# Gate-building phase reworked: one matmul per token over paired high/low one-hots, with the work split across Pool, ScalarE and VectorE

A Trainium2 kernel in raw Bass, reviewed for correctness before it was run.

## The reference

~~~python
import jax, jax.numpy as jnp
from jax import lax
import numpy as np
D_MODEL = 1024
BATCH = 1
SEQ = 512
DEPTH = 1
PLE_DIM = 256
ATTN_HEADS = 8
ATTN_HEAD_DIM = 64
ATTN_WIDTH = ATTN_HEADS * ATTN_HEAD_DIM
Q_BLOCK = 128
CONV_WIDTH = ATTN_WIDTH
CONV_K = 3
N_BRANCH = 2
PEER_HEADS = 8
PEER_NKEYS = 128
PEER_N_EXPERTS = PEER_NKEYS * PEER_NKEYS
PEER_QDIM = 256
PEER_HALF = PEER_QDIM // 2
PEER_TOPK = 16
TOKEN_CHUNK = 128
EPS = 1e-6
IN_SIZES = [ATTN_WIDTH, ATTN_WIDTH, ATTN_WIDTH, ATTN_HEADS,
            CONV_WIDTH, CONV_WIDTH, CONV_WIDTH, D_MODEL, D_MODEL]
IN_TOTAL = sum(IN_SIZES)
IN_SPLITS = np.cumsum(IN_SIZES)[:-1].tolist()
kernel_name = "fox_shortconv_peer_hybrid"
def rmsnorm(x, g):
    xf = x.astype(jnp.float32)
    y = xf * lax.rsqrt(jnp.mean(xf * xf, axis=-1, keepdims=True) + EPS) * g.astype(jnp.float32)
    return y.astype(x.dtype)
def forgetting_attention(q, k, v, f_logit):
    B, S, H, Dh = q.shape
    nb = S // Q_BLOCK
    log_f = jax.nn.log_sigmoid(f_logit.astype(jnp.float32))
    c = jnp.cumsum(log_f, axis=1).transpose(0, 2, 1)
    qb = q.reshape(B, nb, Q_BLOCK, H, Dh).transpose(1, 0, 3, 2, 4)
    cqb = c.reshape(B, H, nb, Q_BLOCK).transpose(2, 0, 1, 3)
    kt = k.transpose(0, 2, 1, 3)
    vt = v.transpose(0, 2, 1, 3)
    k_pos = jnp.arange(S)
    scale = ATTN_HEAD_DIM ** -0.5
    def block(args):
        qi, cqi, i = args
        logits = (jnp.einsum('bhqd,bhkd->bhqk', qi, kt).astype(jnp.float32) * scale
                  + cqi[..., :, None] - c[:, :, None, :])
        q_pos = i * Q_BLOCK + jnp.arange(Q_BLOCK)
        mask = k_pos[None, :] <= q_pos[:, None]
        logits = jnp.where(mask, logits, -jnp.inf)
        w = jax.nn.softmax(logits, axis=-1)
        return jnp.einsum('bhqk,bhkd->bhqd', w.astype(vt.dtype), vt)
    out = lax.map(block, (qb, cqb, jnp.arange(nb)))
    return out.transpose(1, 0, 3, 2, 4).reshape(B, S, H * Dh)
def causal_depthwise_conv(z, w):
    C = z.shape[-1]
    return lax.conv_general_dilated(
        z, w[:, None, :].astype(z.dtype), window_strides=(1,),
        padding=[(CONV_K - 1, 0)], dimension_numbers=('NWC', 'WIO', 'NWC'),
        feature_group_count=C)
def peer(h, w_q, k1, k2, u, v):
    B, S, D = h.shape
    q = jnp.einsum('bsd,dhe->bshe', h, w_q)
    s1 = jnp.einsum('bshe,hne->bshn', q[..., :PEER_HALF], k1).astype(jnp.float32)
    s2 = jnp.einsum('bshe,hne->bshn', q[..., PEER_HALF:], k2).astype(jnp.float32)
    v1, i1 = lax.top_k(s1, PEER_TOPK)
    v2, i2 = lax.top_k(s2, PEER_TOPK)
    cand_s = (v1[..., :, None] + v2[..., None, :]).reshape(B, S, PEER_HEADS, PEER_TOPK * PEER_TOPK)
    cand_i = (i1[..., :, None] * PEER_NKEYS + i2[..., None, :]).reshape(B, S, PEER_HEADS, PEER_TOPK * PEER_TOPK)
    top_s, top_j = lax.top_k(cand_s, PEER_TOPK)
    ids = jnp.take_along_axis(cand_i, top_j, axis=-1)
    gates = jax.nn.softmax(top_s, axis=-1)
    T = B * S
    nc = T // TOKEN_CHUNK
    hf = h.reshape(nc, TOKEN_CHUNK, D)
    idf = ids.reshape(nc, TOKEN_CHUNK, PEER_HEADS, PEER_TOPK)
    gf = gates.reshape(nc, TOKEN_CHUNK, PEER_HEADS, PEER_TOPK)
    def chunk(args):
        hc, ic, gc = args
        u_sel = u[ic]
        act = jax.nn.gelu(jnp.einsum('td,thkd->thk', hc, u_sel), approximate=False)
        wgt = gc.astype(hc.dtype) * act
        return jnp.einsum('thk,thkd->td', wgt, v[ic])
    return lax.map(chunk, (hf, idf, gf)).reshape(B, S, D)
def setup_inputs(seed: int = 0) -> dict:
    key = jax.random.key(seed)
    ks = jax.random.split(key, 20)
    D = D_MODEL
    f32 = jnp.float32
    nrm = lambda k, shape, s: jax.random.normal(k, shape, f32) * s
    return {
        "x": nrm(ks[0], (BATCH, SEQ, D), 1.0),
        "p": nrm(ks[1], (DEPTH, BATCH, SEQ, PLE_DIM), 1.0),
        "g_mix": 1.0 + nrm(ks[2], (DEPTH, D), 0.02),
        "w_in": nrm(ks[3], (DEPTH, D, IN_TOTAL), D ** -0.5),
        "b_f": jax.random.uniform(ks[4], (DEPTH, ATTN_HEADS), f32, 1.0, 6.0),
        "conv_w": nrm(ks[5], (DEPTH, CONV_K, CONV_WIDTH), CONV_K ** -0.5),
        "w_branch": nrm(ks[6], (DEPTH, N_BRANCH, ATTN_WIDTH, D), ATTN_WIDTH ** -0.5),
        "w_out": nrm(ks[7], (DEPTH, D, D), D ** -0.5),
        "g_ffn": 1.0 + nrm(ks[8], (DEPTH, D), 0.02),
        "w_peer_q": nrm(ks[9], (DEPTH, D, PEER_HEADS, PEER_QDIM), D ** -0.5),
        "peer_k1": nrm(ks[10], (DEPTH, PEER_HEADS, PEER_NKEYS, PEER_HALF), PEER_HALF ** -0.5),
        "peer_k2": nrm(ks[11], (DEPTH, PEER_HEADS, PEER_NKEYS, PEER_HALF), PEER_HALF ** -0.5),
        "peer_u": nrm(ks[12], (DEPTH, PEER_N_EXPERTS, D), D ** -0.5),
        "peer_v": nrm(ks[13], (DEPTH, PEER_N_EXPERTS, D), PEER_HEADS ** -0.5),
        "g_ple": 1.0 + nrm(ks[14], (DEPTH, D), 0.02),
        "w_ple_gate": nrm(ks[15], (DEPTH, D, D), D ** -0.5),
        "w_ple_proj": nrm(ks[16], (DEPTH, PLE_DIM, D), PLE_DIM ** -0.5),
        "g_final": 1.0 + nrm(ks[17], (D,), 0.02),
    }
def reference(x, p, g_mix, w_in, b_f, conv_w, w_branch, w_out, g_ffn, w_peer_q,
              peer_k1, peer_k2, peer_u, peer_v, g_ple, w_ple_gate, w_ple_proj, g_final):
    B, S, D = x.shape
    for i in range(DEPTH):
        h = rmsnorm(x, g_mix[i])
        proj = h @ w_in[i]
        q, k, v, f_logit, gb, gc_in, xc, g_attn, g_conv = jnp.split(proj, IN_SPLITS, axis=-1)
        attn = forgetting_attention(
            q.reshape(B, S, ATTN_HEADS, ATTN_HEAD_DIM),
            k.reshape(B, S, ATTN_HEADS, ATTN_HEAD_DIM),
            v.reshape(B, S, ATTN_HEADS, ATTN_HEAD_DIM),
            f_logit + b_f[i])
        conv = gb * causal_depthwise_conv(gc_in * xc, conv_w[i])
        branches = jnp.stack([attn, conv], axis=0)
        y_br = jnp.einsum('nbsc,ncd->nbsd', branches, w_branch[i])
        gates = jax.nn.sigmoid(jnp.stack([g_attn, g_conv], axis=0))
        merged = jnp.sum(gates * y_br, axis=0)
        x = x + merged @ w_out[i]
        x = x + peer(rmsnorm(x, g_ffn[i]), w_peer_q[i], peer_k1[i], peer_k2[i], peer_u[i], peer_v[i])
        ple_gate = jax.nn.sigmoid(rmsnorm(x, g_ple[i]) @ w_ple_gate[i])
        x = x + ple_gate * (p[i] @ w_ple_proj[i])
    return rmsnorm(x, g_final)
_drawn_inputs = setup_inputs
def setup_inputs(seed=0):
    import zlib
    import numpy as np
    out = dict(_drawn_inputs(seed))
    spreads = {}
    factors = {'g_ple': 42.925, 'g_final': 8.249}
    for name, (base, spread) in spreads.items():
        noise = np.random.default_rng([zlib.crc32(name.encode()), seed]).standard_normal(out[name].shape)
        drawn = base * np.exp(spread * noise) if base else spread * noise
        out[name] = __import__('jax').numpy.asarray(drawn.astype(out[name].dtype))
    for name, factor in factors.items():
        out[name] = (out[name] * factor).astype(out[name].dtype)
    return out
~~~

## The kernel before

This version passed the check below.

Parts that the change does not touch are left out, as marked.

~~~python
from contextlib import ExitStack
import concourse.bass as bass
from concourse import mybir
F32 = mybir.dt.float32
F32R = mybir.dt.float32r
BF16 = mybir.dt.bfloat16
U32 = mybir.dt.uint32
ALU = mybir.AluOpType
ACT = mybir.ActivationFunctionType
AX = mybir.AxisListType
P = 128
T = 512
TT = T // P
D = 1024
DC = D // P
HEADS = 8
PAIRS = HEADS // 2
HD = 64
CW = 512
CC = CW // P
TAPS = 3
PH = 8
NK = 128
TOPK = 16
HK = PH * TOPK
CAND = TOPK * TOPK
PLE = 256
EPS = 1e-6
MASKED = -3.0e38
UW = 1024
U_V = 0
U_MIX = U_V + 4
N_MIX = 5 * PAIRS
U_MERGE = U_MIX + N_MIX
N_MERGE = 3 * DC
U_OUT = U_MERGE + N_MERGE
U_PQ = U_OUT + DC
N_PQ = 2 * PH
U_DENSE = U_PQ + N_PQ
GB = 4
GROUPS = NK // GB
ROUTE_U = 32
GATE_U = 16
EARLY = (ROUTE_U + GATE_U * TT) // GB
U_GATE = U_DENSE + ROUTE_U
U_S0 = U_GATE + GATE_U * TT
U_V0 = U_S0 + GB
U_SV = U_V0 + GB * EARLY
U_PLE = U_DENSE + 2 * NK
N_UNITS = U_PLE + DC + 2
RAW = 4
SL = 8
MIX = ["q", "k"]
for _i in range(PAIRS):
    MIX += ["C", "x"] + (["q", "k"] if _i < PAIRS - 1 else []) + ["B"]
PAIR_CHUNKS = [36, 36, 40, 32]
def pair_share(pair, s):
    start, n = sum(PAIR_CHUNKS[:pair]), PAIR_CHUNKS[pair]
    return range(start + n * s // (2 * TT), start + n * (s + 1) // (2 * TT))
GT = 32
CH = T // GT
HB = 8
QUAD = 4
EXP_AT = (7, 13, 18, 23)
CHOSEN_AT = (9, 15, 21, 28)
def peer_block_kernel(nc, xT, pT, stream, w_f, b_f, conv_w, gains, keysT, gate_dram, gelu_dram, outT):
    ctx = ExitStack()
    with ctx:
        def sb(name, shape, dt, where=ctx):
            return where.enter_context(nc.sbuf_tensor(name, shape, dt))
        def sem(name):
            return ctx.enter_context(nc.semaphore(name))
        x = sb("x", [P, DC, T], F32)
        hh = sb("hh", [P, DC, T], F32R)
        hl = sb("hl", [P, DC, T], F32R)
        raw = sb("raw", [P, RAW, UW], F32)
        wh = sb("wh", [P, SL, UW], F32R)
        wl = sb("wl", [P, SL, UW], F32R)
        ones = sb("ones", [P, P], F32)
        mean_w = sb("mean_w", [P, 1], F32)
        eps = sb("eps", [P, 1], F32)
        factor = sb("factor", [P, TT], F32)
        ident = sb("ident", [P, P], F32)
        iota_nk = sb("iota_nk", [P, NK], F32)
        iota_k = sb("iota_k", [P, TOPK], BF16)
        gain = sb("gain", [P, 4, DC], F32)
# ... lines 87 to 128 left out
        hf1 = gout[:, 2:4, :]
        i1T = sb("i1T", [P, T], F32, rt)
        i2T = sb("i2T", [P, T], F32, rt)
        gT = sb("gT", [P, T], F32, rt)
        gT_h = sb("gT_h", [P, T], F32R, rt)
        gT_l = sb("gT_l", [P, T], F32R, rt)
        rs = ExitStack()
        keys = sb("keys", [P, N_PQ, NK], F32, rs)
        qT = hf1
        scores = sb("scores", [P, 2, TT, NK], F32, rs)
        cand = sb("cand", [P, PH, TOPK, TOPK], F32, rs)
        v12 = sb("v12", [P, TT, N_PQ, TOPK], F32, rs)
        i12 = sb("i12", [P, TT, N_PQ, TOPK], U32, rs)
        i12b = sb("i12b", [P, N_PQ, TOPK], BF16, rs)
        top = sb("top", [P, PH, TOPK], F32, rs)
        topj = sb("topj", [P, PH, TOPK], U32, rs)
        rank = sb("rank", [P, 2, HK], U32, rs)
        rankb = sb("rankb", [P, 2, HK], BF16, rs)
        onehot = sb("onehot", [P, HK, TOPK], BF16, rs)
        gsum = sb("gsum", [P, 2, PH], F32, rs)
        chosen = sb("chosen", [P, 2, 3, HK], F32, rs)
        rs.close()
        gs = ExitStack()
        hot = sb("hot", [P, 2, 3, HB, NK], F32R, gs)
        stage = sb("stage", [P, 2, NK, GT], F32, gs)
        gs.close()
        rt.close()
        ex = ExitStack()
        gate = sb("gate", [P, 2, CH, GB, GT], F32, ex)
        gelu_in = sb("gelu_in", [P, 2, GB, T], F32, ex)
        wt = sb("wt", [P, 2, T], F32, ex)
        act_h = sb("act_h", [P, 2, GB, T], F32R, ex)
        act_l = sb("act_l", [P, 2, GB, T], F32R, ex)
        ex.close()
        pl = ExitStack()
        sq2 = sb("sq2", [P, 2, T], F32, pl)
        hf2 = sb("hf2", [P, 2, T], F32, pl)
        pt = sb("pt", [P, 2, T], F32, pl)
        pt_h = sb("pt_h", [P, 2, T], F32R, pl)
# ... lines 168 to 172 left out
        psum = [ctx.enter_context(nc.psum_tensor(f"bank{b}", [P, T], F32)) for b in range(8)]
# ... lines 174 to 210 left out
        pair_out = sem("pair_out")
        sig_done = sem("sig_done")
        mg_out = sem("mg_out")
        mh_ready = sem("mh_ready")
        ml_ready = sem("ml_ready")
        wo_out = sem("wo_out")
        pq_out = sem("pq_out")
        sc_ready = sem("sc_ready")
        sc_out = sem("sc_out")
        top_ready = sem("top_ready")
        gexp = sem("gexp")
        chosen_ready = sem("chosen_ready")
        chT_ready = sem("chT_ready")
        chT_out = sem("chT_out")
        hot_ready = sem("hot_ready")
        sc_used = sem("sc_used")
        hot_own = sem("hot_own")
        quad_done = sem("quad_done")
        quad_out = sem("quad_out")
        stage_out = [sem(f"stage_out{i}") for i in range(2)]
        gelu_out = [sem(f"gelu_out{i}") for i in range(4)]
        early_done = sem("early_done")
        gelu_back = [sem(f"gelu_back{i}") for i in range(2)]
        gate_in = [sem(f"gate_in{i}") for i in range(2)]
        gelu_done = sem("gelu_done")
        wcopy = sem("wcopy")
        rows_ready = sem("rows_ready")
        wf_split = sem("wf_split")
        w_done = sem("w_done")
        wsplit = sem("wsplit")
        o_ready = sem("o_ready")
        o_out = sem("o_out")
# ... lines 243 to 259 left out
        def _(sp):
# ... lines 261 to 266 left out
            with sp.Fori(1, N_UNITS // SL) as i:
                for u in range(SL):
                    sp.wait_ge(lo_done, SL * i + (u - RAW + 1))
                    sp.dma_start(raw[:, u % RAW, :],
                                 stream[bass.ds(SL * i + u, 1)].rearrange("o p w -> p (o w)")).then_inc(raw_in[u % RAW], 16)
            for n in range(N_UNITS // SL * SL, N_UNITS):
                sp.wait_ge(lo_done, n - RAW + 1)
# ... lines 274 to 279 left out
        def _(pool):
            nc.gpsimd.memset(mean_w[:], 1.0 / D).then_inc(consts, 1)
            nc.gpsimd.memset(ones[:], 1.0).then_inc(consts, 1)
            nc.gpsimd.memset(eps[:], EPS).then_inc(consts, 1)
            nc.gpsimd.memset(ident[:], 0.0).then_inc(consts, 1)
            nc.gpsimd.memset(tri[:], 1.0).then_inc(consts, 1)
            nc.gpsimd.memset(mask[:], 0.0).then_inc(consts, 1)
            pool.wait_ge(consts, 6)
            nc.gpsimd.affine_select(out=ident[:], in_=ident[:], compare_op=ALU.not_equal, fill=1.0, base=0,
                                    pattern=[[-1, P]], channel_multiplier=1).then_inc(consts2, 1)
            nc.gpsimd.affine_select(out=tri[:], in_=tri[:], compare_op=ALU.is_ge, fill=0.0, base=0,
                                    pattern=[[1, T]], channel_multiplier=-1).then_inc(consts2, 1)
            nc.gpsimd.affine_select(out=mask[:], in_=mask[:], compare_op=ALU.is_ge, fill=MASKED, base=0,
                                    pattern=[[-1, P]], channel_multiplier=1).then_inc(consts2, 1)
            nc.gpsimd.iota(iota_nk[:], pattern=[[1, NK]], base=0, channel_multiplier=0,
                           allow_small_or_imprecise_dtypes=True).then_inc(consts2, 1)
            nc.gpsimd.iota(iota_k[:], pattern=[[1, TOPK]], base=0, channel_multiplier=0,
                           allow_small_or_imprecise_dtypes=True).then_inc(consts2, 1)
            def low(u, unit):
                pool.wait_ge(hi_done, unit + 1)
                nc.gpsimd.tensor_tensor(wl[:, u, :], raw[:, u % RAW, :], wh[:, u, :].bitcast(F32),
                                        ALU.subtract).then_inc(lo_done, 1)
            for u in range(SL):
                low(u, u)
            with pool.Fori(1, N_UNITS // SL) as i:
                for u in range(SL):
                    low(u, SL * i + u)
            for n in range(N_UNITS // SL * SL, N_UNITS):
                low(n % SL, n)
        @block.tensor
        def _(pe):
            def three(out, ah, al, bh, bl, start, stop):
                nc.tensor.matmul(out, ah, bh, start=start, stop=False)
                nc.tensor.matmul(out, ah, bl, start=False, stop=False)
                return nc.tensor.matmul(out, al, bh, start=False, stop=stop)
            def w(part, n, c):
                return part[:, n % SL, c * P:(c + 1) * P]
            def project(n, bank, c0=0, c1=DC):
                for c in range(c0, c1):
                    if c == 0:
                        pe.wait_ge(lo_done, n + 1)
                    last = three(psum[bank][:], w(wh, n, c), w(wl, n, c), hh[:, c, :], hl[:, c, :], c == 0, c == DC - 1)
                if c1 == DC:
                    last.then_inc(unit_used, 1)
                return last
            def project_pair(n, bank, chunks_ready, before):
                pe.wait_ge(lo_done, n + 2)
                for c in range(DC):
# ... lines 328 to 389 left out
            for pair in range(PAIRS):
                for s in range(2 * TT):
# ... lines 392 to 398 left out
                    if s == 0:
                        pe.wait_ge(aug_in[pair % 2], 64 * (pair // 2 + 1))
                        wait_mix_out(pe, 5 * pair if pair else 1)
                    if g >= 2:
                        pe.wait_ge(exp_done, g - 1)
                    nc.tensor.matmul(psum[3 + g % 2][:, 0:(qi + 1) * P], qa[rows(e), pair % 2, e, qi * P:(qi + 1) * P],
                                     ka[rows(e), pair % 2, e, 0:(qi + 1) * P], start=True, stop=True).then_inc(logits_ready, 1)
                    if g >= 2:
                        transposes(g - 2)
# ... lines 408 to 460 left out
            score(N_PQ - 1)
            def block_scores(slot, lo_needed, bank, c0=0, c1=DC):
                for c in range(c0, c1):
                    if c == 0:
                        pe.wait_ge(lo_done, lo_needed)
                    cols = slice(c * P, (c + 1) * P)
                    last = three(psum[bank][:], wh[:, slot, cols], wl[:, slot, cols], hh[:, c, :], hl[:, c, :],
                                 c == 0, c == DC - 1)
                if c1 == DC:
                    last.then_inc(unit_used, 1)
            def chosen_transposed(tt):
                for k in range(3):
                    pe.wait_ge(chosen_ready, 3 * tt + k + 1)
                    nc.tensor.transpose(psum[4 + k][:, tt * P:(tt + 1) * P], chosen[:, tt % 2, k, :], ident[:]).then_inc(chT_ready, 1)
            pe.wait_ge(sc_out, N_PQ)
            for u in range(ROUTE_U):
                for tt in range(TT):
                    if CHOSEN_AT[tt] == u:
                        chosen_transposed(tt)
                if u < 2:
                    pe.wait_ge(pq_out, N_PQ)
                else:
                    pe.wait_ge(early_done, u - 1)
                block_scores(u % SL, U_DENSE + u + 1, u % 2)
            for tt in range(TT):
                if CHOSEN_AT[tt] == ROUTE_U:
                    chosen_transposed(tt)
            quads, share = P // QUAD, GATE_U * DC * QUAD // P
            def gates_of(i, first):
                for q in range(quads):
                    if not (first and q < 4):
                        pe.wait_ge(quad_out, quads * i + (q - 3))
                    batch = q * QUAD // HB
                    pe.wait_ge(hot_ready, P // HB * i + (batch + 1))
                    u, c0 = q * share // DC, q * share % DC
                    if c0 == 0:
                        pe.wait_ge(early_done, GATE_U * i + (ROUTE_U + u - 1))
                        pe.wait_ge(lo_done, U_GATE + GATE_U * i + (u + 1))
                    slot = (U_GATE + u) % SL
                    for n in range(3 * share):
                        c, which = c0 + n // 3, n % 3
                        cols = slice(c * P, (c + 1) * P)
                        last = nc.tensor.matmul(psum[u % 2][:], (wl if which == 2 else wh)[:, slot, cols],
                                                (hl if which == 1 else hh)[:, c, :],
                                                start=c == 0 and which == 0, stop=c == DC - 1 and which == 2)
                        if n < 2 * QUAD:
                            k, part = n // 2, n % 2
                            tok = q * QUAD % HB + k
                            small = nc.tensor.matmul(psum[2 + q % 4][:, k * NK:(k + 1) * NK], hot[:, batch % 2, 0, tok, :],
                                                     hot[:, batch % 2, 1 + part, tok, :], start=part == 0, stop=part == 1)
                            if n == 2 * QUAD - 1:
                                small.then_inc(quad_done, 1)
                    if c0 + share == DC:
                        last.then_inc(unit_used, 1)
            pe.wait_ge(chT_out, 3)
            gates_of(0, True)
            with pe.Fori(1, TT) as i:
                gates_of(i, False)
            def scores_of(first_slot, unit0, blocks_before):
                for j in range(GB):
                    if blocks_before is not None:
                        pe.wait_ge(w_done, blocks_before + (j + 1))
                    block_scores(first_slot + j, unit0 + (j + 1), j)
            def values_of(first_slot, unit0, parity, blocks, outs_before):
                pe.wait_ge(lo_done, unit0 + GB)
                pe.wait_ge(wsplit, blocks)
                for dc in range(DC):
                    if outs_before is not None or dc >= 4:
                        pe.wait_ge(o_out, (0 if outs_before is None else outs_before) + (dc - 3))
                    for j in range(GB):
                        last = three(psum[4 + dc % 4][:], wh[:, first_slot + j, dc * P:(dc + 1) * P],
# ... lines 532 to 535 left out
                    if dc < DC - 1:
                        last.then_inc(o_ready, 1)
            pe.wait_ge(quad_out, T // QUAD)
            pe.wait_ge(early_done, GB * EARLY)
            scores_of(U_S0 % SL, U_S0, None)
# ... lines 541 to 554 left out
            values_of((U_PLE - GB) % SL, U_PLE - GB, (GROUPS - 1) % 2, NK, DC * (GROUPS - 1))
            pe.wait_ge(w_done, NK)
            pe.wait_ge(pp_split, 4)
            for half in range(2):
# ... lines 559 to 577 left out
        def _(act):
            for dst, src in ((gain, gains), (wf, w_f), (bfb, b_f), (convw, conv_w)):
                act.dma_start(dst[:], src).then_inc(const_in, 16)
            def high(n, turn=None):
                act.wait_ge(raw_in[n % RAW], 16 * (n // RAW + 1) if turn is None else turn)
                nc.scalar.activation(wh[:, n % SL, :], raw[:, n % RAW, :], ACT.Copy).then_inc(hi_done, 1)
            def next_high(n, i=None):
                if i is None:
# ... lines 586 to 599 left out
            def norm(k, hfb, highs=()):
                root(k)
                for c in range(DC):
                    act.wait_ge(hf_ready, DC * k + c + 1)
                    nc.scalar.activation(hh[:, c, :], hfb[:, c % 2, :], ACT.Copy).then_inc(hh_ready, 1)
                    for after, n in highs:
                        if after == c:
# ... lines 607 to 634 left out
            def mix_out(m):
# ... lines 636 to 638 left out
                if kind == "C":
                    if pair >= 1:
                        act.wait_ge(mix_dve, 2 * pair - 1)
                    nc.scalar.activation(c_in, psum[m % 3][:], ACT.Copy).then_inc(mix_act, 1)
                    return
                dst = qa if kind == "q" else ka
# ... lines 645 to 659 left out
            def probs_out(g):
# ... lines 661 to 663 left out
                qi = g % TT
                nc.scalar.activation(probsT[:, 0:(qi + 1) * P], psum[5][:, 0:(qi + 1) * P], ACT.Copy).then_inc(pT_out, 1)
            for pair in range(PAIRS):
                for s in range(2 * TT):
# ... lines 668 to 687 left out
            for dc in range(DC):
                b = 4 * (dc % 2)
                for k, buf in enumerate((sig_a, sig_c)):
# ... lines 691 to 693 left out
                    elif dc == 0:
                        act.wait_ge(pv_done, 2 * TT * PAIRS)
                        act.wait_ge(mix_dve, by_dve(len(MIX)))
                    nc.scalar.activation(buf[:, dc % 2, :], psum[b + k][:], ACT.Sigmoid).then_inc(sig_done, 1)
                    next_high(U_MERGE + 3 * dc + k)
                next_high(U_MERGE + 3 * dc + 2)
            for c in range(DC):
                if c == 0:
                    act.wait_ge(unit_used, U_OUT)
                act.wait_ge(mg_out, c + 1)
                nc.scalar.activation(hh[:, c, :], merged[:, c, :], ACT.Copy).then_inc(mh_ready, 1)
            act.dma_start(keys[:], keysT).then_inc(keys_in, 16)
            for c in range(DC):
# ... lines 707 to 710 left out
            def score_out(n):
# ... lines 712 to 714 left out
                nc.scalar.activation(scores[:, n % 2], psum[2 + n % 2][:].rearrange("p (t n) -> p t n", t=TT),
                                     ACT.Copy).then_inc(sc_out, 1)
            for n in range(N_PQ):
                act.wait_ge(unit_used, U_PQ + n + 1)
                if n >= 2:
                    act.wait_ge(sc_ready, n - 1)
                nc.scalar.activation(qT[:, n % 2, :], psum[n % 2][:], ACT.Copy).then_inc(pq_out, 1)
                next_high(U_PQ + n)
                if n >= 1:
                    score_out(n - 1)
            score_out(N_PQ - 1)
            def early_gelu(bank, buf, used, before):
                act.wait_ge(unit_used, used)
                if before is not None:
                    act.wait_ge(gelu_out[buf], before)
                nc.scalar.activation(gout[:, buf, :], psum[bank][:], ACT.Gelu).then_inc(early_done, 1)
            def store_gelu(buf, done, block):
                act.wait_ge(early_done, done)
                act.dma_start(gelu_dram[block], gout[:, buf, :]).then_inc(gelu_out[buf], 16)
            for u in range(ROUTE_U):
                for tt in range(TT):
                    if EXP_AT[tt] == u:
                        act.wait_ge(top_ready, tt + 1)
                        nc.scalar.activation(top[:], top[:], ACT.Exp).then_inc(gexp, 1)
                early_gelu(u % 2, u % 4, U_DENSE + u + 1, 16 * (u // 4) if u >= 4 else None)
                next_high(U_DENSE + u)
                store_gelu(u % 4, u + 1, u)
            quads = P // QUAD
            def gates_of(i, first):
                for q in range(quads):
                    chunk, k = divmod(q, GT // QUAD)
                    act.wait_ge(quad_done, quads * i + (q + 1))
                    if k == 0 and not (first and chunk < 2):
                        act.wait_ge(stage_out[chunk % 2], 32 * i + 16 * (chunk // 2))
                    nc.scalar.activation(stage[:, chunk % 2, :, QUAD * k:QUAD * (k + 1)].rearrange("p a t -> p t a"),
                                         psum[2 + q % 4][:].rearrange("p (t a) -> p t a", t=QUAD), ACT.Copy).then_inc(quad_out, 1)
                    if q % (quads // GATE_U) == quads // GATE_U - 1:
                        u = q // (quads // GATE_U)
                        early_gelu(u % 2, u % 4, U_GATE + GATE_U * i + (u + 1),
                                   16 * (ROUTE_U // 4) + 16 * (GATE_U // 4) * i + 16 * (u // 4))
                        if first:
                            next_high(U_GATE + u)
                        else:
                            next_high(U_GATE + u, (GATE_U, i))
                        store_gelu(u % 4, GATE_U * i + (ROUTE_U + u + 1),
                                   ROUTE_U + u if first else bass.ds(GATE_U * i + (ROUTE_U + u), 1))
                    if k == GT // QUAD - 1:
                        act.wait_ge(quad_out, quads * i + (q + 1))
                        dst = gate_dram[chunk] if first else gate_dram[bass.ds((P // GT) * i + chunk, 1)].rearrange("o b a t -> (o b) a t")
                        act.dma_start(dst, stage[:, chunk % 2]).then_inc(stage_out[chunk % 2], 16)
            gates_of(0, True)
            with act.Fori(1, TT) as i:
                gates_of(i, False)
            for par in range(2):
                act.wait_ge(stage_out[par], 16 * (CH // 2))
            for buf in range(4):
                act.wait_ge(gelu_out[buf], 16 * (GB * EARLY // 4))
            def load_gates(parity, blocks):
                act.dma_start(gate[:, parity], gate_dram[:, :, blocks, :].rearrange("c b a t -> b c a t")).then_inc(gate_in[parity], 16)
            def load_gelus(parity, blocks):
                act.dma_start(gelu_in[:, parity], gelu_dram[blocks].rearrange("a b t -> b a t")).then_inc(gelu_back[parity], 16)
            def gelus(unit0, i=None):
                for j in range(GB):
                    act.wait_ge(unit_used, unit0 + (j + 1) if i is None else 16 * i + (unit0 + (j + 1)))
                    nc.scalar.activation(psum[j][:], psum[j][:], ACT.Gelu).then_inc(gelu_done, 1)
                    next_high(unit0 + j, None if i is None else (16, i))
            def highs_after(unit0, i=None):
                for j in range(GB):
                    next_high(unit0 + j, None if i is None else (16, i))
            for g in range(2):
                load_gates(g, slice(GB * g, GB * g + GB))
# ... lines 786 to 813 left out
            for g in (GROUPS - 2, GROUPS - 1):
# ... lines 815 to 819 left out
                highs_after(unit0 + GB)
            act.wait_ge(w_done, NK)
            act.dma_start(pt[:], pT).then_inc(p_in, 16)
            for c in range(DC):
# ... lines 824 to 841 left out
        def _(dve):
# ... lines 843 to 849 left out
            def add_square(k, sqb, c):
# ... lines 851 to 853 left out
                else:
                    dve.wait_ge(sq_used, DC * k + c)
                    nc.vector.tensor_tensor(rstd[:], rstd[:], sqb[:, c % 2, :], ALU.add).then_inc(sq_used, 1)
            def norm(k, hfb):
                dve.wait_ge(std_ready, k + 1)
                link(nc.vector.reciprocal(factor[:], factor[:]))
                for tt in range(TT):
                    nc.vector.tensor_scalar(rstd[:, tt * P:(tt + 1) * P], ident[:], factor[:, tt:tt + 1], None,
                                            ALU.mult).then_inc(diag_ready, 1)
                dve.wait_ge(row_ready, k + 1)
                if k == 3:
                    for c in range(DC):
                        nc.vector.scalar_tensor_tensor(out=outb[:, c, :], in0=x[:, c, :], scalar=gain[:, k, c:c + 1],
                                                       in1=psum[7][:], op0=ALU.mult, op1=ALU.mult).then_inc(out_ready, 1)
                    return
                for c in range(DC + 1):
                    if c < DC:
                        if c >= 2:
                            dve.wait_ge(h_ready, DC * k + c - 1)
                        nc.vector.scalar_tensor_tensor(out=hfb[:, c % 2, :], in0=x[:, c, :], scalar=gain[:, k, c:c + 1],
                                                       in1=psum[7][:], op0=ALU.mult, op1=ALU.mult).then_inc(hf_ready, 1)
                    if c >= 1:
                        dve.wait_ge(hf_ready, DC * k + c)
# ... lines 877 to 903 left out
            nc.vector.tensor_copy(cum[:], psum[5][0:HEADS, :]).then_inc(cum_out, 1)
            nc.vector.tensor_scalar(ncum[:], psum[5][0:HEADS, :], -1.0, None, ALU.mult).then_inc(cum_out, 1)
            def mix_out(m):
                kind, pair = MIX[m], (m - 2) // 5
                dve.wait_ge(unit_used, U_MIX + m + 1)
                if kind == "x":
                    dve.wait_ge(mix_act, by_act(m))
                    nc.vector.tensor_tensor(z[:, TAPS - 1:], psum[m % 3][:], c_in, ALU.mult).then_inc(mix_dve, 1)
                    dve.wait_ge(mix_dve, by_dve(m) + 1)
                    link(nc.vector.tensor_scalar(cv, z[:, 2:2 + T], convw[:, 2, pair:pair + 1], None, ALU.mult))
# ... lines 914 to 916 left out
                    return
                nc.vector.tensor_tensor(cv, psum[m % 3][:], cv, ALU.mult).then_inc(mix_dve, 1)
                dve.wait_ge(mix_dve, by_dve(m) + 1)
                link(nc.vector.tensor_copy(conv_h[:, pair, :], cv))
# ... lines 921 to 927 left out
            for pair in range(PAIRS):
                for s in range(2 * TT):
# ... lines 930 to 939 left out
                    nc.vector.tensor_reduce(nmax[:, g % 3:g % 3 + 1], bank[:, 0:(qi + 1) * P], AX.X, ALU.max,
                                            negate=True).then_inc(max_ready, 1)
                    dve.wait_ge(exp_done, g + 1)
                    link(nc.vector.reciprocal(rsum[:, g % 3:g % 3 + 1], rsum[:, g % 3:g % 3 + 1]))
                    row = probs[g % 3][:, 0:(qi + 1) * P]
                    nc.vector.tensor_scalar(row, row, rsum[:, g % 3:g % 3 + 1], None, ALU.mult).then_inc(probs_ready, 1)
                    if pair >= 1 and s == 3:
                        pair_done(pair - 1)
            pair_done(PAIRS - 1)
            for dc in range(DC):
# ... lines 950 to 953 left out
                link(nc.vector.tensor_tensor(sig_c[:, dc % 2, :], psum[b + 3][:], sig_c[:, dc % 2, :], ALU.mult))
                nc.vector.tensor_tensor(merged[:, dc, :], sig_a[:, dc % 2, :], sig_c[:, dc % 2, :], ALU.add).then_inc(mg_out, 1)
            for c in range(DC):
                dve.wait_ge(mg_out, c + 1)
                dve.wait_ge(mh_ready, c + 1)
                nc.vector.tensor_tensor(hl[:, c, :], merged[:, c, :], hh[:, c, :].bitcast(F32), ALU.subtract).then_inc(ml_ready, 1)
            for dc in range(DC):
                dve.wait_ge(unit_used, U_OUT + dc + 1)
                nc.vector.tensor_tensor(x[:, dc, :], psum[dc % 4][:], x[:, dc, :], ALU.add).then_inc(wo_out, 1)
                if dc >= 1:
                    add_square(1, sq1, dc - 1)
# ... lines 965 to 985 left out
            for tt in range(TT):
# ... lines 987 to 1001 left out
                for side in range(2):
                    if side == 0 and tt >= 2:
                        dve.wait_ge(chT_ready, 3 * (tt - 1))
                    elif side == 1:
                        dve.wait_ge(chosen_ready, 3 * tt + 1)
                    link(nc.vector.tensor_tensor(onehot[:], rankb[:, side, :].unsqueeze(2).to_broadcast([P, HK, TOPK]),
                                                 iota_k[:].unsqueeze(1).to_broadcast([P, HK, TOPK]), ALU.is_equal))
                    hot4 = onehot[:].rearrange("p (h k) r -> p h k r", h=PH)
                    link(nc.vector.tensor_tensor(hot4, hot4, ii[:, :, side, :].unsqueeze(2).to_broadcast([P, PH, TOPK, TOPK]),
                                                 ALU.mult))
                    nc.vector.tensor_reduce(chosen[:, tt % 2, side, :], onehot[:], AX.X, ALU.add).then_inc(chosen_ready, 1)
                dve.wait_ge(gexp, tt + 1)
                link(nc.vector.tensor_reduce(gsum[:, 0, :], top[:], AX.X, ALU.add))
                link(nc.vector.reciprocal(gsum[:, 0, :], gsum[:, 0, :]))
                nc.vector.tensor_tensor(chosen[:, tt % 2, 2, :].rearrange("p (h k) -> p h k", h=PH), top[:],
                                        gsum[:, 0, :].unsqueeze(2).to_broadcast([P, PH, TOPK]),
                                        ALU.mult).then_inc(chosen_ready, 1)
            dve.wait_ge(chT_ready, 3 * TT)
            nc.vector.tensor_copy(i1T[:], psum[4][:]).then_inc(chT_out, 1)
            nc.vector.tensor_copy(i2T[:], psum[5][:]).then_inc(chT_out, 1)
            nc.vector.tensor_copy(gT[:], psum[6][:]).then_inc(chT_out, 1)
            dve.wait_ge(chT_out, 3)
            link(nc.vector.tensor_copy(gT_h[:], gT[:]))
            link(nc.vector.tensor_tensor(gT_l[:], gT[:], gT_h[:].bitcast(F32), ALU.subtract))
            def one_hots(buf, batch, first):
                if not first:
                    dve.wait_ge(quad_done, HB // QUAD * batch - HB // QUAD)
                at = slice(HB * batch, HB * batch + HB) if first else bass.ds(HB * batch, HB)
                keys_b = iota_nk[:].unsqueeze(1).to_broadcast([P, HB, NK])
                first_key = hot[:, buf, 2].bitcast(F32)
                nc.vector.tensor_tensor(hot[:, buf, 2], keys_b, i1T[:, at].unsqueeze(2).to_broadcast([P, HB, NK]),
                                        ALU.is_equal).then_inc(hot_own, 1)
                nc.vector.tensor_tensor(hot[:, buf, 0], keys_b, i2T[:, at].unsqueeze(2).to_broadcast([P, HB, NK]), ALU.is_equal)
                dve.wait_ge(hot_own, 2 * batch + 1)
                nc.vector.tensor_tensor(hot[:, buf, 1], first_key,
                                        gT_h[:, at].bitcast(F32).unsqueeze(2).to_broadcast([P, HB, NK]), ALU.mult).then_inc(hot_own, 1)
                dve.wait_ge(hot_own, 2 * batch + 2)
                nc.vector.tensor_tensor(hot[:, buf, 2], first_key,
                                        gT_l[:, at].bitcast(F32).unsqueeze(2).to_broadcast([P, HB, NK]), ALU.mult).then_inc(hot_ready, 1)
            for k in range(2):
                one_hots(k, k, True)
            with dve.Fori(1, T // HB // 2) as i:
                for k in range(2):
                    one_hots(k, 2 * i + k, False)
            def weigh(parity, blocks, gate_turn, early_turn, buffer_free):
                for j in range(GB):
                    if early_turn is None:
                        dve.wait_ge(gelu_done, blocks + (j + 1 - GB * EARLY))
                        gelu = psum[j][:]
                    else:
                        gelu = gelu_in[:, parity, j, :]
                    if j == 0:
                        dve.wait_ge(gate_in[parity], gate_turn)
                        if early_turn is not None:
                            dve.wait_ge(gelu_back[parity], early_turn)
                        if buffer_free is not None:
                            dve.wait_ge(unit_used, buffer_free)
                    nc.vector.tensor_tensor(wt[:, j % 2, :].rearrange("p (c t) -> p c t", c=CH),
                                            gelu.rearrange("p (c t) -> p c t", c=CH), gate[:, parity, :, j, :],
                                            ALU.mult).then_inc(w_done, 1)
                    dve.wait_ge(w_done, blocks + (j + 1))
                    nc.vector.tensor_copy(act_h[:, parity, j, :], wt[:, j % 2, :]).then_inc(wcopy, 1)
                    dve.wait_ge(wcopy, blocks + (j + 1))
                    nc.vector.tensor_tensor(act_l[:, parity, j, :], wt[:, j % 2, :], act_h[:, parity, j, :].bitcast(F32),
                                            ALU.subtract).then_inc(wsplit, 1)
            def add_values(outs, unit0, squares=False):
                for dc in range(DC):
                    if dc < DC - 1:
                        dve.wait_ge(o_ready, outs + (dc + 1))
                    else:
                        dve.wait_ge(unit_used, unit0 + GB)
                    nc.vector.tensor_tensor(x[:, dc, :], psum[4 + dc % 4][:], x[:, dc, :], ALU.add).then_inc(o_out, 1)
                    if squares and dc >= 1:
                        add_square(2, sq2, dc - 1)
            SENT = DC - 1
# ... lines 1077 to 1103 left out
            for dc in range(DC):
                dve.wait_ge(ple_sig, dc + 1)
                link(nc.vector.tensor_tensor(upd[:, dc % 2, :], psum[2 + dc % 4][:], sg[:, dc % 2, :], ALU.mult))
                nc.vector.tensor_tensor(x[:, dc, :], x[:, dc, :], upd[:, dc % 2, :], ALU.add).then_inc(ple_out, 1)
                if dc >= 1:
                    add_square(3, sq2, dc - 1)
# ... lines 1110 to 1142 left out
def kernel(**inputs):
# ... lines 1144 to 1161 left out
    args = {n: nc.dram_tensor(n, v.shape, mybir.dt.from_np(v.dtype), kind="ExternalInput").ap() for n, v in arrays.items()}
    gate_dram = nc.dram_tensor("gate_dram", (CH, P, NK, GT), F32, kind="Internal").ap()
    gelu_dram = nc.dram_tensor("gelu_dram", (GB * EARLY, P, T), F32, kind="Internal").ap()
    outT = nc.dram_tensor("outT", (DC, P, T), F32, kind="ExternalOutput").ap()
# ... lines 1166 to 1169 left out
~~~

## The change

The gate matrices are built from four-token quads in a ring of four one-hot buffers. One matmul per token produces the high-part and low-part products side by side, instead of two accumulating matmuls. Pool takes over the low-gate multiply, between its weight splits. ScalarE copies the high halves from PSUM into `stage` and VectorE adds the low halves, so VectorE has less one-hot work and PE issues fewer small matmuls.

~~~diff
--- before.py
+++ after.py
@@ -58,10 +58,12 @@
     start, n = sum(PAIR_CHUNKS[:pair]), PAIR_CHUNKS[pair]
     return range(start + n * s // (2 * TT), start + n * (s + 1) // (2 * TT))
 GT = 32
 CH = T // GT
-HB = 8
 QUAD = 4
+QUADS = P // QUAD
+HOTS = 4
+LATER = [(QUADS - q - 1) % 3 for q in range(3)]
 EXP_AT = (7, 13, 18, 23)
 CHOSEN_AT = (9, 15, 21, 28)
 def peer_block_kernel(nc, xT, pT, stream, w_f, b_f, conv_w, gains, keysT, gate_dram, gelu_dram, outT):
     ctx = ExitStack()
@@ -148,9 +150,10 @@
         gsum = sb("gsum", [P, 2, PH], F32, rs)
         chosen = sb("chosen", [P, 2, 3, HK], F32, rs)
         rs.close()
         gs = ExitStack()
-        hot = sb("hot", [P, 2, 3, HB, NK], F32R, gs)
+        hot2 = sb("hot2", [P, HOTS, QUAD, NK], F32R, gs)
+        hot1 = sb("hot1", [P, HOTS, QUAD, 2, NK], F32R, gs)
         stage = sb("stage", [P, 2, NK, GT], F32, gs)
         gs.close()
         rt.close()
         ex = ExitStack()
@@ -222,10 +225,12 @@
         chosen_ready = sem("chosen_ready")
         chT_ready = sem("chT_ready")
         chT_out = sem("chT_out")
         hot_ready = sem("hot_ready")
+        equal_ready = sem("equal_ready")
+        high_out = sem("high_out")
+        high_ready = sem("high_ready")
         sc_used = sem("sc_used")
-        hot_own = sem("hot_own")
         quad_done = sem("quad_done")
         quad_out = sem("quad_out")
         stage_out = [sem(f"stage_out{i}") for i in range(2)]
         gelu_out = [sem(f"gelu_out{i}") for i in range(4)]
@@ -298,11 +303,25 @@
             def low(u, unit):
                 pool.wait_ge(hi_done, unit + 1)
                 nc.gpsimd.tensor_tensor(wl[:, u, :], raw[:, u % RAW, :], wh[:, u, :].bitcast(F32),
                                         ALU.subtract).then_inc(lo_done, 1)
+            def low_gates(buf, quad):
+                pool.wait_ge(high_ready, quad + 1)
+                at = slice(QUAD * quad, QUAD * quad + QUAD) if isinstance(quad, int) else bass.ds(QUAD * quad, QUAD)
+                equal = hot1[:, buf, :, 1, :]
+                nc.gpsimd.tensor_tensor(equal, equal.bitcast(F32), gT_l[:, at].bitcast(F32).unsqueeze(2).to_broadcast([P, QUAD, NK]),
+                                        ALU.mult).then_inc(hot_ready, 1)
             for u in range(SL):
                 low(u, u)
-            with pool.Fori(1, N_UNITS // SL) as i:
+            with pool.Fori(1, U_GATE // SL) as i:
+                for u in range(SL):
+                    low(u, SL * i + u)
+            with pool.Fori(0, T // QUAD // (2 * SL)) as i:
+                for u in range(SL):
+                    for k in range(2):
+                        low_gates((2 * u + k) % HOTS, 2 * SL * i + (2 * u + k))
+                    low(u, SL * i + (U_GATE + u))
+            with pool.Fori((U_GATE + T // QUAD // 2) // SL, N_UNITS // SL) as i:
                 for u in range(SL):
                     low(u, SL * i + u)
             for n in range(N_UNITS // SL * SL, N_UNITS):
                 low(n % SL, n)
@@ -484,15 +503,16 @@
                 block_scores(u % SL, U_DENSE + u + 1, u % 2)
             for tt in range(TT):
                 if CHOSEN_AT[tt] == ROUTE_U:
                     chosen_transposed(tt)
-            quads, share = P // QUAD, GATE_U * DC * QUAD // P
+            share = GATE_U * DC // QUADS
             def gates_of(i, first):
-                for q in range(quads):
-                    if not (first and q < 4):
-                        pe.wait_ge(quad_out, quads * i + (q - 3))
-                    batch = q * QUAD // HB
-                    pe.wait_ge(hot_ready, P // HB * i + (batch + 1))
+                for q in range(QUADS):
+                    if q >= 3:
+                        pe.wait_ge(quad_out, QUADS * i + (q - 2))
+                    elif not first:
+                        pe.wait_ge(quad_out, QUADS * i - LATER[q])
+                    pe.wait_ge(hot_ready, QUADS * i + (q + 1))
                     u, c0 = q * share // DC, q * share % DC
                     if c0 == 0:
                         pe.wait_ge(early_done, GATE_U * i + (ROUTE_U + u - 1))
                         pe.wait_ge(lo_done, U_GATE + GATE_U * i + (u + 1))
@@ -502,14 +522,14 @@
                         cols = slice(c * P, (c + 1) * P)
                         last = nc.tensor.matmul(psum[u % 2][:], (wl if which == 2 else wh)[:, slot, cols],
                                                 (hl if which == 1 else hh)[:, c, :],
                                                 start=c == 0 and which == 0, stop=c == DC - 1 and which == 2)
-                        if n < 2 * QUAD:
-                            k, part = n // 2, n % 2
-                            tok = q * QUAD % HB + k
-                            small = nc.tensor.matmul(psum[2 + q % 4][:, k * NK:(k + 1) * NK], hot[:, batch % 2, 0, tok, :],
-                                                     hot[:, batch % 2, 1 + part, tok, :], start=part == 0, stop=part == 1)
-                            if n == 2 * QUAD - 1:
+                        if n % 2 == 1 and n < 2 * QUAD:
+                            k = n // 2
+                            bank = psum[2 + 2 * (q % 3) + k // 2]
+                            small = nc.tensor.matmul(bank[:, k % 2 * 2 * NK:(k % 2 + 1) * 2 * NK], hot2[:, q % HOTS, k, :],
+                                                     hot1[:, q % HOTS, k].rearrange("p s n -> p (s n)"), start=True, stop=True)
+                            if k == QUAD - 1:
                                 small.then_inc(quad_done, 1)
                     if c0 + share == DC:
                         last.then_inc(unit_used, 1)
             pe.wait_ge(chT_out, 3)
@@ -738,19 +758,22 @@
                         nc.scalar.activation(top[:], top[:], ACT.Exp).then_inc(gexp, 1)
                 early_gelu(u % 2, u % 4, U_DENSE + u + 1, 16 * (u // 4) if u >= 4 else None)
                 next_high(U_DENSE + u)
                 store_gelu(u % 4, u + 1, u)
-            quads = P // QUAD
             def gates_of(i, first):
-                for q in range(quads):
+                for q in range(QUADS):
                     chunk, k = divmod(q, GT // QUAD)
-                    act.wait_ge(quad_done, quads * i + (q + 1))
+                    act.wait_ge(quad_done, QUADS * i + (q + 1))
                     if k == 0 and not (first and chunk < 2):
                         act.wait_ge(stage_out[chunk % 2], 32 * i + 16 * (chunk // 2))
-                    nc.scalar.activation(stage[:, chunk % 2, :, QUAD * k:QUAD * (k + 1)].rearrange("p a t -> p t a"),
-                                         psum[2 + q % 4][:].rearrange("p (t a) -> p t a", t=QUAD), ACT.Copy).then_inc(quad_out, 1)
-                    if q % (quads // GATE_U) == quads // GATE_U - 1:
-                        u = q // (quads // GATE_U)
+                    for half in range(2):
+                        parts = psum[2 + 2 * (q % 3) + half][:].rearrange("p (t s a) -> p t s a", t=2, s=2)
+                        at = QUAD * k + 2 * half
+                        out = nc.scalar.activation(stage[:, chunk % 2, :, at:at + 2].rearrange("p a t -> p t a"),
+                                                   parts[:, :, 0, :], ACT.Copy)
+                    out.then_inc(high_out, 1)
+                    if q % (QUADS // GATE_U) == QUADS // GATE_U - 1:
+                        u = q // (QUADS // GATE_U)
                         early_gelu(u % 2, u % 4, U_GATE + GATE_U * i + (u + 1),
                                    16 * (ROUTE_U // 4) + 16 * (GATE_U // 4) * i + 16 * (u // 4))
                         if first:
                             next_high(U_GATE + u)
@@ -758,9 +781,9 @@
                             next_high(U_GATE + u, (GATE_U, i))
                         store_gelu(u % 4, GATE_U * i + (ROUTE_U + u + 1),
                                    ROUTE_U + u if first else bass.ds(GATE_U * i + (ROUTE_U + u), 1))
                     if k == GT // QUAD - 1:
-                        act.wait_ge(quad_out, quads * i + (q + 1))
+                        act.wait_ge(quad_out, QUADS * i + (q + 1))
                         dst = gate_dram[chunk] if first else gate_dram[bass.ds((P // GT) * i + chunk, 1)].rearrange("o b a t -> (o b) a t")
                         act.dma_start(dst, stage[:, chunk % 2]).then_inc(stage_out[chunk % 2], 16)
             gates_of(0, True)
             with act.Fori(1, TT) as i:
@@ -1022,28 +1045,39 @@
             nc.vector.tensor_copy(gT[:], psum[6][:]).then_inc(chT_out, 1)
             dve.wait_ge(chT_out, 3)
             link(nc.vector.tensor_copy(gT_h[:], gT[:]))
             link(nc.vector.tensor_tensor(gT_l[:], gT[:], gT_h[:].bitcast(F32), ALU.subtract))
-            def one_hots(buf, batch, first):
-                if not first:
-                    dve.wait_ge(quad_done, HB // QUAD * batch - HB // QUAD)
-                at = slice(HB * batch, HB * batch + HB) if first else bass.ds(HB * batch, HB)
-                keys_b = iota_nk[:].unsqueeze(1).to_broadcast([P, HB, NK])
-                first_key = hot[:, buf, 2].bitcast(F32)
-                nc.vector.tensor_tensor(hot[:, buf, 2], keys_b, i1T[:, at].unsqueeze(2).to_broadcast([P, HB, NK]),
-                                        ALU.is_equal).then_inc(hot_own, 1)
-                nc.vector.tensor_tensor(hot[:, buf, 0], keys_b, i2T[:, at].unsqueeze(2).to_broadcast([P, HB, NK]), ALU.is_equal)
-                dve.wait_ge(hot_own, 2 * batch + 1)
-                nc.vector.tensor_tensor(hot[:, buf, 1], first_key,
-                                        gT_h[:, at].bitcast(F32).unsqueeze(2).to_broadcast([P, HB, NK]), ALU.mult).then_inc(hot_own, 1)
-                dve.wait_ge(hot_own, 2 * batch + 2)
-                nc.vector.tensor_tensor(hot[:, buf, 2], first_key,
-                                        gT_l[:, at].bitcast(F32).unsqueeze(2).to_broadcast([P, HB, NK]), ALU.mult).then_inc(hot_ready, 1)
-            for k in range(2):
-                one_hots(k, k, True)
-            with dve.Fori(1, T // HB // 2) as i:
-                for k in range(2):
-                    one_hots(k, 2 * i + k, False)
+            def one_hots(buf, quad):
+                at = slice(QUAD * quad, QUAD * quad + QUAD) if isinstance(quad, int) else bass.ds(QUAD * quad, QUAD)
+                keys_q = iota_nk[:].unsqueeze(1).to_broadcast([P, QUAD, NK])
+                equal = hot1[:, buf, :, 1, :]
+                nc.vector.tensor_tensor(equal, keys_q, i1T[:, at].unsqueeze(2).to_broadcast([P, QUAD, NK]),
+                                        ALU.is_equal).then_inc(equal_ready, 1)
+                nc.vector.tensor_tensor(hot2[:, buf], keys_q, i2T[:, at].unsqueeze(2).to_broadcast([P, QUAD, NK]),
+                                        ALU.is_equal)
+                dve.wait_ge(equal_ready, quad + 1)
+                nc.vector.tensor_tensor(hot1[:, buf, :, 0, :], equal.bitcast(F32),
+                                        gT_h[:, at].bitcast(F32).unsqueeze(2).to_broadcast([P, QUAD, NK]),
+                                        ALU.mult).then_inc(high_ready, 1)
+            def gates_of(i, first, last):
+                for q in range(QUADS):
+                    chunk, k = divmod(q, GT // QUAD)
+                    dve.wait_ge(quad_done, QUADS * i + (q + 1))
+                    if not (last and q >= QUADS - HOTS):
+                        one_hots(q % HOTS, QUADS * i + (q + HOTS))
+                    dve.wait_ge(high_out, QUADS * i + (q + 1))
+                    for half in range(2):
+                        parts = psum[2 + 2 * (q % 3) + half][:].rearrange("p (t s a) -> p t s a", t=2, s=2)
+                        at = QUAD * k + 2 * half
+                        sums = stage[:, chunk % 2, :, at:at + 2].rearrange("p a t -> p t a")
+                        out = nc.vector.tensor_tensor(sums, parts[:, :, 1, :], sums, ALU.add)
+                    out.then_inc(quad_out, 1)
+            for k in range(HOTS):
+                one_hots(k, k)
+            gates_of(0, True, False)
+            with dve.Fori(1, TT - 1) as i:
+                gates_of(i, False, False)
+            gates_of(TT - 1, False, True)
             def weigh(parity, blocks, gate_turn, early_turn, buffer_free):
                 for j in range(GB):
                     if early_turn is None:
                         dve.wait_ge(gelu_done, blocks + (j + 1 - GB * EARLY))
~~~

## The check

The check is the build for the chip, then a run in the instruction-level simulator with its race detector on. The run must end, and the outputs must be finite and agree with the reference within bounds. The ways it can end:

A. it passes
B. a data race: two accesses to the same memory (SBUF, PSUM or DRAM) that nothing orders, a PSUM bank conflict among them
C. a semaphore race: a wait that different increments can meet, or an increment or clear that is not ordered with a wait and can change what the wait sees
D. deadlock or hang: instructions wait on each other for ever, whether the build finds the cycle, the simulator stops, or the run times out
E. NaN or inf turns up in an output or on the way
F. wrong values: finite, but they differ from the reference by more than the check allows
G. a read of memory that was never written or still holds another tile's data, or an access out of bounds
H. the build refuses the kernel: no space, an operand or instruction that the hardware rules do not allow, or a check of the builder such as low-precision accumulation
I. the chip stops the program with an error

## The review, before the run

**`stage` into `gate_dram` (highest risk).** `stage` now has two writers. ScalarE copies the high halves and signals `high_out`. VectorE waits for `high_out`, runs `nc.vector.tensor_tensor(sums, parts[:, :, 1, :], sums, ALU.add)` and signals `quad_out`.

The store must therefore follow `quad_out`. Before the change it did, with `act.wait_ge(quad_out, quads * i + (q + 1))`. Now the line is `act.wait_ge(quad_done, QUADS * i + (q + 1))`. `quad_done` is PE's matmul signal, and ScalarE already waited for that same count at the head of the same `q`, so the wait adds nothing.

Take q=7, the end of chunk 0:
- ScalarE has passed `quad_done >= 8`, copied both halves, run `early_gelu` and `store_gelu`, and then issues the DMA.
- `store_gelu` waits on `early_done`, which ScalarE itself increments. That can cover ScalarE's own copies but says nothing about VectorE.
- VectorE's add for quad 7 waits for `quad_done >= 8`, issues `one_hots` for quad 11, waits for `high_out >= 8`, and only then writes `stage[:, 0, :, 28:32]`.
- No semaphore leads from that write to the DMA's read.

PE's wait at quad q, `quad_out >= QUADS * i + (q - 2)`, covers quads up to q-3 and not q itself. The same hole occurs at all 16 chunk stores. If the DMA wins, gates lose their low parts. The final `stage_out` waits also fail to cover the last adds before that memory is reused.

**Weight prefetch against `low_gates` (second risk).** Pool now does `low(104+U)` only after `low_gates(2U)` and `low_gates(2U+1)`. SP loads raw unit n only after `lo_done >= n-3`.

The distance used by `next_high` is not shown. If it is SL=8:
- At route u=30, ScalarE needs raw 110, hence `low(106)`, hence quads 4 and 5.
- VectorE issues quad 5 only after `high_out >= 1`, which ScalarE has not reached.
- That would be a deadlock before any stage store. A distance of 6 or less is free of it.

This is the main alternative outcome.

**Hot ring: safe.** `one_hots(q % HOTS, q + HOTS)` follows `quad_done >= q+1`, so PE has finished with the buffer. VectorE's multiply reads `equal` before `high_ready`, and Pool overwrites it in place after that. PE waits for `hot_ready`, which covers `hot2` through VectorE's order.

**PSUM sets: safe.** Quads use banks 2–7 in three pairs. For q>=3 the wait `q - 2` equals the count for quad q-3. Across trips `LATER` = [1, 0, 2], matching last users 30, 31 and 29. ScalarE and VectorE readers of one bank are ordered by `high_out`. The tensors formerly in banks 2–7 are covered by `sc_out` and `chT_out`.

**Accumulation: safe.** Each 256-column matmul is its own `start=True, stop=True` group. The Trainium skill page "PSUM — Partial Sum Buffer" says such a start clears written-bits across the bank but leaves the data, so the neighbouring finished half survives.

**Counts: safe.** There are 128 quads: 4 primed and 124 issued in `gates_of`, with the last four skipped. Pool runs 8×16 = 128 `low_gates` and units 104–167; its next loop starts at 168/8 = 21. `high_out`, `quad_done` and `quad_out` each reach 128.

**Layout and space: safe.** 8 KiB plus 16 KiB replaces the old 24 KiB, so `stage` stays where it was. The `(t s a)` view matches two tokens × {high, low} × 128. Pool touches no PSUM.

**Numerics: safe.** High plus low is now summed on VectorE in fp32 rather than in PSUM.

The least trusted place is the wait in front of `act.dma_start(dst, stage[:, chunk % 2])`.

A 2%, B 62%, C 1%, D 31%, E 0.5%, F 2%, G 0.5%, H 0.5%, I 0.5%.

Forecast: B

## The result

The version deadlocked.

~~~text
DeadlockException: Deadlock detected!
simulate(): machine quiescent with 18 timeline(s) still parked — deadlock:
  core 0 I-10658: parked on SemWait { wait: SyncWait { sync_type: semaphore, id: 160, ant_name: Some("high_out"), wait_mode: sem_ge_imm, wait_value: Some(1), wait_reg: None }, receive_overhead_ns: 7 }
  core 0 I-10659: parked on DeviceAcquire { device: Engine { engine: DVE, component: WAIT_STAGE }, role: OTHER, parts: DeviceParts { mask: 65535, mode: 0 } }
  core 0 I-10661: parked on DeviceAcquire { device: Engine { engine: DVE, component: WAIT_STAGE }, role: OTHER, parts: DeviceParts { mask: 65535, mode: 0 } }
  core 0 I-10662: parked on DeviceAcquire { device: Engine { engine: DVE, component: WAIT_STAGE }, role: OTHER, parts: DeviceParts { mask: 65535, mode: 0 } }
  core 0 I-10664: parked on DeviceAcquire { device: Engine { engine: DVE, component: WAIT_STAGE }, role: OTHER, parts: DeviceParts { mask: 65535, mode: 0 } }
  core 0 I-10666: parked on DeviceAcquire { device: Engine { engine: DVE, component: WAIT_STAGE }, role: OTHER, parts: DeviceParts { mask: 65535, mode: 0 } }
  core 0 I-10667: parked on DeviceAcquire { device: Engine { engine: DVE, component: WAIT_STAGE }, role: OTHER, parts: DeviceParts { mask: 65535, mode: 0 } }
  core 0 I-10669: parked on DeviceAcquire { device: Engine { engine: DVE, component: WAIT_STAGE }, role: OTHER, parts: DeviceParts { mask: 65535, mode: 0 } }
  core 0 I-10670: parked on DeviceAcquire { device: Engine { engine: DVE, component: WAIT_STAGE }, role: OTHER, parts: DeviceParts { mask: 65535, mode: 0 } }
  core 0 I-10677: parked on DeviceAcquire { device: Engine { engine: DVE, component: ISSUE_QUEUE }, role: OTHER, parts: DeviceParts { mask: 65535, mode: 0 } }
  core 0 I-12438: parked on SemWait { wait: SyncWait { sync_type: semaphore, id: 112, ant_name: Some("lo_done"), wait_mode: sem_ge_reg, wait_value: None, wait_reg: Some("SP_tmp_104") }, receive_overhead_ns: 0 }
  core 0 I-12448: parked on SemWait { wait: SyncWait { sync_type: semaphore, id: 161, ant_name: Some("high_ready"), wait_mode: sem_ge_reg, wait_value: None, wait_reg: Some("Pool_tmp_308") }, receive_overhead_ns: 8 }
  core 0 I-3809: parked on SemWait { wait: SyncWait { sync_type: semaphore, id: 171, ant_name: Some("early_done"), wait_mode: sem_ge_imm, wait_value: Some(32), wait_reg: None }, receive_overhead_ns: 12 }
  core 0 I-7791: parked on SemWait { wait: SyncWait { sync_type: semaphore, id: 109, ant_name: Some("raw_in2"), wait_mode: sem_ge_imm, wait_value: Some(448), 
~~~

## The repair

A later version passed the same check. Against the failing version:

~~~diff
--- before.py
+++ after.py
@@ -306,27 +306,34 @@
                                         ALU.subtract).then_inc(lo_done, 1)
             def low_gates(buf, quad):
                 pool.wait_ge(high_ready, quad + 1)
                 at = slice(QUAD * quad, QUAD * quad + QUAD) if isinstance(quad, int) else bass.ds(QUAD * quad, QUAD)
                 equal = hot1[:, buf, :, 1, :]
                 nc.gpsimd.tensor_tensor(equal, equal.bitcast(F32), gT_l[:, at].bitcast(F32).unsqueeze(2).to_broadcast([P, QUAD, NK]),
                                         ALU.mult).then_inc(hot_ready, 1)
             for u in range(SL):
                 low(u, u)
-            with pool.Fori(1, U_GATE // SL) as i:
+            with pool.Fori(1, U_GATE // SL + 1) as i:
                 for u in range(SL):
                     low(u, SL * i + u)
-            with pool.Fori(0, T // QUAD // (2 * SL)) as i:
+            def gates_and_units(i, last):
                 for u in range(SL):
-                    for k in range(2):
-                        low_gates((2 * u + k) % HOTS, 2 * SL * i + (2 * u + k))
-                    low(u, SL * i + (U_GATE + u))
-            with pool.Fori((U_GATE + T // QUAD // 2) // SL, N_UNITS // SL) as i:
+                    if not (last and u == SL - 1):
+                        for k in range(2):
+                            low_gates((2 * u + 2 + k) % HOTS, 2 * SL * i + (2 * u + 2 + k))
+                    low(u, SL * i + (U_GATE + SL + u))
+            for k in range(2):
+                low_gates(k, k)
+            turns = TT * QUADS // (2 * SL)
+            with pool.Fori(0, turns - 1) as i:
+                gates_and_units(i, False)
+            gates_and_units(turns - 1, True)
+            with pool.Fori(U_GATE // SL + turns + 1, N_UNITS // SL) as i:
                 for u in range(SL):
                     low(u, SL * i + u)
             for n in range(N_UNITS // SL * SL, N_UNITS):
                 low(n % SL, n)
         @block.tensor
         def _(pe):
             def three(out, ah, al, bh, bl, start, stop):
                 nc.tensor.matmul(out, ah, bh, start=start, stop=False)
                 nc.tensor.matmul(out, ah, bl, start=False, stop=False)
~~~

## Why

The fault is the order of work on Pool in the new loop:

`for k in range(2):` / `low_gates((2 * u + k) % HOTS, 2 * SL * i + (2 * u + k))` / `low(u, SL * i + (U_GATE + u))`

Weight unit 104+U now stands behind quads 2U and 2U+1. Before the change Pool did only `low` here, so its weight splits did not wait directly on VectorE's one-hots.

The code order on each engine:

- **ScalarE.** `next_high(U_DENSE + u)` stands in the route loop. The first `high_out` increment comes later, in `gates_of(0, True)`.
- **VectorE.** It primes quads 0 to 3. In `gates_of`, at q=0, it issues quad 4 and then waits with `dve.wait_ge(high_out, QUADS * i + (q + 1))`, that is 1. Quad 5 comes after that wait, at q=1.
- **Pool.** In the first trip at u=2 it runs `low_gates` for quads 4 and 5, and then `low` for unit 106.
- **SP.** The load of raw unit 110 (8·13+6) waits for `lo_done` of 104+6−3 = 107, which is `low` for unit 106.

The message fits this. `raw_in2` at 448 is 16·28, so n//4 = 27 and n%4 = 2, which gives unit 110. The wait for 32 on `early_done` is PE's at q=2 of its first trip, where u=1 and the value is ROUTE_U+1−1. PE has already passed q=0, which needs 31. So `early_done` stands at 31, and ScalarE is in route step u=30 at `next_high(102)`. Its distance is therefore 8.

The cycle follows:

1. ScalarE waits for SP to load raw 110.
2. SP waits for Pool to finish unit 106.
3. Pool waits for `high_ready` 6, from quad 5.
4. VectorE, which owes quad 5, is parked on `high_out` 1.
5. `high_out` 1 lies further on in ScalarE's own stream.

PE is stuck behind this cycle and is not a member of it. The register-held wait values of SP and Pool are not printed; 107 and 6 are counted from the code.

The fault is not confined to the boundary of the route loop. At gate step u ScalarE needs raw 112+u, hence unit 108+u, hence quad 2u+9. VectorE issues that quad only after `high_out` 2u+5, while ScalarE has given 2u+2. With u counted across the four trips, the count given was three short of the count needed at each gate step up to 59 (counted, not run).

The repair puts eight more weight units, one full ring, in front of Pool's first gate quad. `pool.Fori(1, U_GATE // SL + 1)` finishes units up to 111 first. The route loop needs raw up to 111, hence `low` only up to 107, so it ends without any gate quad.

After that, `low` for unit 112+v stands behind quads up to 2v+3. At gate step u≥4 ScalarE needs unit 108+u, hence quad 2u−5 at most. VectorE issues that quad after `high_out` 2u−9, and ScalarE has already given 2u+2. This removes the cycle and does not merely quiet a checker.

The rest of the diff is bookkeeping for the shift. Two quads stand in front, and the last turn omits a pair, so 2+2·63 = 128 quads. Units 112 to 175 run in eight turns, and the next loop starts at 22, that is unit 176.

No line of ScalarE, VectorE or PE changed. The repaired version passed with the race detector on, so the store of `stage` needed no change. That store is preceded by `act.wait_ge(quad_out, QUADS * i + (q + 1))`.

The body of `next_high` past its first line is not printed, and the tool's list is cut off. The distance of 8 is derived from the message.

## On a chip

The same circular wait would hang the chip, because it lies in the program's own semaphores and engine order and not in a checker's rule. This rests on the code and on the Trainium skill page "Debugging Trainium Hangs", which lists unsatisfiable semaphore waits as a cause of kernel-level hangs; it was not run on a chip.

## The review in hindsight

The review worked out the true cause and then chose another letter. Its second risk named route u=30, raw 110, `low(106)`, quad 5 and `high_out >= 1`. The run printed the waits for raw 110 and for `high_out` 1, and the rest of its message fits. It made this depend on a distance of 8, which is in lines left out, and gave D 31%.

The step that went wrong is the first risk: "Now the line is `act.wait_ge(quad_done, QUADS * i + (q + 1))`." That line stands at the head of the q loop. The line in front of the store, under `if k == GT // QUAD - 1:`, reads `act.wait_ge(quad_out, QUADS * i + (q + 1))`. The hunk changes only `quads` to `QUADS` and keeps the semaphore. VectorE increments `quad_out` after its add, so the store is ordered, and the race that took 62% did not exist. Reading the two lines of that hunk again would have closed it.

With that gone, the distance was the one open question. `next_high(U_DENSE + u)` follows at once on `early_gelu`, which waits for the unit's `unit_used`, in a ring of `SL` = 8 slots. That made a refill of the slot just freed the likely reading.

## What to carry to other kernels

When an engine that feeds a prefetch ring is given a second job that waits on a consumer, write down how far ahead the ring must run and which item of the second job stands in front of each refill. Then compare the count the consumer has given at that point with the count the second job needs; here 2u+2 was given and 2u+5 needed. Do this also at the boundary where the loop before the new phase still prefetches into it. Before calling a race, copy the wait in front of the access from the code and check the semaphore's name.
